# A change to a kernel

A Trainium2 kernel in Tile. Each change is traced through the code before it is run; then its result is given, and at the end why.

## The inputs

From the reference program:

~~~python
D_MODEL = 1024
BATCH = 1
SEQ = 2048
DEPTH = 2
N_MIXERS = 4
CONV_WIDTH = 3
CONV_DIM = D_MODEL
DIL_WINDOWS = (128, 512, 2048)
DIL_RATES = (1, 4, 16)
DIL_HEADS = 8
DIL_HEAD_DIM = D_MODEL // DIL_HEADS
DIL_DIM = DIL_HEADS * DIL_HEAD_DIM
SWA_HALF = 128
SWA_Q_HEADS = 16
SWA_KV_HEADS = 4
SWA_HEAD_DIM = 64
SWA_DIM = SWA_Q_HEADS * SWA_HEAD_DIM
DIFF_HEADS = 8
DIFF_HEAD_DIM = D_MODEL // (2 * DIFF_HEADS)
DIFF_DIM = DIFF_HEADS * 2 * DIFF_HEAD_DIM
Q_BLOCK = 128
ROPE_THETA = 10000.0
NORM_EPS = 1e-6
SUBLN_EPS = 1e-5
NEG_INF = -1e30
kernel_name = "hybrid_interleaved_bidir_encoder"
_drawn_inputs = setup_inputs
def setup_inputs(seed: int = 0) -> dict:
    key = jax.random.key(seed)
    ks = iter(jax.random.split(key, 32))
    nrm = lambda shape, s: jax.random.normal(next(ks), shape, jnp.float32) * s
    D = D_MODEL
    nA, nB, nC, nD = (_layers_of_type(t) for t in range(N_MIXERS))
    G = len(DIL_RATES)
    swa_in = 2 * SWA_DIM + 2 * SWA_KV_HEADS * SWA_HEAD_DIM
    return dict(
        x=nrm((BATCH, SEQ, D), 1.0),
        c=nrm((BATCH, D), 1.0),
        norm_g=1.0 + nrm((DEPTH, D), 0.02),
        w_mod=nrm((DEPTH, D, 3 * D), 0.5 * D ** -0.5),
        b_mod=nrm((DEPTH, 3 * D), 0.02),
        conv_w_in=nrm((nA, D, 4 * CONV_DIM), D ** -0.5),
        conv_k=nrm((nA, CONV_WIDTH, CONV_DIM), CONV_WIDTH ** -0.5),
        conv_w_out=nrm((nA, CONV_DIM, D), CONV_DIM ** -0.5),
        dil_w_in=nrm((nB, D, (2 * G + 2) * DIL_DIM), D ** -0.5),
        dil_w_out=nrm((nB, DIL_DIM, D), DIL_DIM ** -0.5),
        swa_w_in=nrm((nC, D, swa_in), D ** -0.5),
        swa_sink=nrm((nC, SWA_Q_HEADS), 1.0),
        swa_w_out=nrm((nC, SWA_DIM, D), SWA_DIM ** -0.5),
        diff_w_in=nrm((nD, D, 4 * DIFF_DIM), D ** -0.5),
        diff_lambda=nrm((nD, 4, DIFF_HEAD_DIM), 0.1),
        diff_subln_g=1.0 + nrm((nD, 2 * DIFF_HEAD_DIM), 0.02),
        diff_w_out=nrm((nD, DIFF_DIM, D), DIFF_DIM ** -0.5),
        final_g=1.0 + nrm((D,), 0.02),
    )
def setup_inputs(seed=0):
    import zlib
    import numpy as np
    out = dict(_drawn_inputs(seed))
    spreads = {}
    factors = {'norm_g': 5.216, 'final_g': 2.87}
    for name, (base, spread) in spreads.items():
        noise = np.random.default_rng([zlib.crc32(name.encode()), seed]).standard_normal(out[name].shape)
        drawn = base * np.exp(spread * noise) if base else spread * noise
        out[name] = __import__('jax').numpy.asarray(drawn.astype(out[name].dtype))
    for name, factor in factors.items():
        out[name] = (out[name] * factor).astype(out[name].dtype)
    return out
~~~

## The kernel

This version passes the check below.

~~~python
import itertools
import concourse.bass as bass
import concourse.tile as tile
from concourse import mybir
from concourse.masks import make_identity
F32 = mybir.dt.float32
F32R = mybir.dt.float32r
AF = mybir.ActivationFunctionType
ALU = mybir.AluOpType
AX = mybir.AxisListType
PSUM = bass.MemoryType.PSUM
DRAM = bass.MemoryType.DRAM
P = 128
S = 2048
D = 1024
KT = D // P
CH = 512
NCH = S // CH
NH = 8
NG = 3
RATES = (1, 4, 16)
EPS = 1e-6
SCALE = 128.0 ** -0.5
C_C, C_G, C_FG, C_B, C_K, C_END = 0, 8, 24, 32, 80, 104
def build(tc, nc, a):
    V, SC, G, PE, SY = nc.vector, nc.scalar, nc.gpsimd, nc.tensor, nc.sync
    const = tc.alloc_tile_pool(name="const", bufs=1)
    dram = tc.alloc_tile_pool(name="dram", bufs=1, space=DRAM)
    x1_d = [dram.tile([P, KT, CH], F32, name=f"x1_d{c}") for c in range(NCH)]
    q_d = [[dram.tile([P, S], F32, name=f"q_d{h}_{g}") for g in range(NG)] for h in range(NH)]
    k_d = [[dram.tile([P, S], F32, name=f"k_d{h}_{g}") for g in range(NG)] for h in range(NH)]
    z_d = [dram.tile([P, S], F32, name=f"z_d{h}") for h in range(NH)]
    v_d = [dram.tile([S, P], F32, name=f"v_d{h}") for h in range(NH)]
    y_d = [dram.tile([P, S], F32, name=f"y_d{h}") for h in range(NH)]
    st_d = [dram.tile([NG, 2 * S], F32, name=f"st_d{h}") for h in range(NH)]
    al_d = [dram.tile([NG, S], F32, name=f"al_d{h}") for h in range(NH)]
    sm = const.tile([P, C_END], F32, name="sm")
    SY.dma_start(out=sm, in_=a["small"])
    ident = const.tile([P, P], F32, name="ident")
    make_identity(nc, ident)
    ones = const.tile([P, P], F32, name="ones")
    V.memset(ones, 1.0)
    sc = const.tile([P, KT], F32, name="sc")
    SC.activation(out=sc, in_=sm[:, C_C:C_C + KT], func=AF.Silu)
    mod = const.tile([P, 48], F32, name="mod")
    amul = const.tile([P, 2 * KT], F32, name="amul")
    tl = const.tile([P, KT], F32, name="tl")
    small = const.tile([P, 8], F32, name="small")
    ps_mm = tc.alloc_tile_pool(name="ps_mm", bufs=7, space=PSUM)
    ps_s = tc.alloc_tile_pool(name="ps_s", bufs=1, space=PSUM)
    def mod_cols(pool, layer, j0, bufs, kb, on_pe=False, slots=None):
        n = 4 * P
        ps = ps_mm.tile([P, CH], F32, name="mm")
        acc = pool.tile([P, n], F32, name="macc", bufs=1)
        row = ps_s.tile([P, CH], F32, name="ss") if on_pe else None
        for k0 in range(0, KT, kb):
            w = next(slots) if slots else pool.tile([P, kb, n], F32, name="mw", bufs=bufs)
            SY.dma_start(out=w, in_=a["w_mod"][layer, k0 * P:(k0 + kb) * P, j0 * P:j0 * P + n]
                         .rearrange("(k p) n -> p k n", p=P))
            for i in range(kb):
                kt = k0 + i
                if on_pe:
                    PE.matmul(row[0:1, :], sc[:, kt:kt + 1], w[:, i, :], start=kt == 0, stop=kt == KT - 1)
                elif kt == 0:
                    V.tensor_scalar(out=acc, in0=w[:, i, :], scalar1=sc[:, 0:1], scalar2=None, op0=ALU.mult)
                else:
                    V.scalar_tensor_tensor(out=acc, in0=w[:, i, :], scalar=sc[:, kt:kt + 1], in1=acc,
                                           op0=ALU.mult, op1=ALU.add)
        col = layer * 24 + j0
        if on_pe:
            SC.copy(out=acc[0:1, :], in_=row[0:1, :])
            for j in range(4):
                PE.transpose(out=ps[:, j:j + 1], in_=acc[0:1, j * P:(j + 1) * P], identity=ident[0:1, 0:1])
            V.tensor_tensor(out=mod[:, col:col + 4], in0=ps[:, 0:4],
                            in1=sm[:, C_B + col:C_B + col + 4], op=ALU.add)
        else:
            for j in range(4):
                PE.transpose(out=ps[:, j * P:(j + 1) * P], in_=acc[:, j * P:(j + 1) * P], identity=ident)
            V.tensor_reduce(out=mod[:, col:col + 4], in_=ps.rearrange("p (j k) -> p j k", k=P),
                            op=ALU.add, axis=AX.X)
            V.tensor_tensor(out=mod[:, col:col + 4], in0=mod[:, col:col + 4],
                            in1=sm[:, C_B + col:C_B + col + 4], op=ALU.add)
        if 8 <= j0 < 16:
            o = layer * KT + j0 - 8
            V.scalar_tensor_tensor(out=amul[:, o:o + 4], in0=mod[:, col:col + 4], scalar=1.0,
                                   in1=sm[:, C_G + o:C_G + o + 4], op0=ALU.add, op1=ALU.mult)
    def load_w(w, raws, src, j0=0, eng=None):
        n = 1024 // src.shape[-1]
        for k0 in range(0, KT, n):
            raw = raws.tile([P, n, src.shape[-1]], F32, name="wraw", bufs=2)
            sl = slice(k0, k0 + n)
            cl = slice(j0, j0 + src.shape[-1])
            SY.dma_start(out=raw, in_=src[:, sl, :])
            SC.copy(out=w[:, 0, sl, cl], in_=raw)
            (eng or G).tensor_tensor(out=w[:, 1, sl, cl], in0=raw, in1=w[:, 0, sl, cl].bitcast(F32), op=ALU.subtract)
    def load_pair(wpool, s0, s1=None, eng=None):
        w = wpool.tile([P, 2, KT, 2 * P], F32R, name="w", bufs=2)
        load_w(w, wpool, s0)
        if s1 is not None:
            load_w(w, wpool, s1, P, eng)
        return w
    def gemm(ps, lhs, rhs, kts=range(KT), start=True, stop=True):
        n = len(kts)
        for i, kt in enumerate(kts):
            for j, (l, r) in enumerate(((0, 0), (0, 1), (1, 0))):
                PE.matmul(ps, lhs(l, kt), rhs(r, kt), start=start and i == 0 and j == 0,
                          stop=stop and i == n - 1 and j == 2)
    def w_of(w, j=0):
        return lambda l, kt: w[:, l, kt, j * P:(j + 1) * P]
    def h_of(slot, lo=0, n=None):
        hi = lo + (n or slot.shape[-1])
        return lambda r, kt: slot[:, r, kt, lo:hi]
    def split(hi, lo, src):
        SC.copy(out=hi, in_=src)
        V.tensor_tensor(out=lo, in0=src, in1=hi.bitcast(F32), op=ALU.subtract)
    def rstd_row(ps, var, r):
        V.tensor_scalar(out=var, in0=ps, scalar1=1.0 / D, scalar2=EPS, op0=ALU.mult, op1=ALU.add)
        SC.activation(out=r, in_=var, func=AF.Sqrt)
        V.reciprocal(out=r, in_=r)
        V.scalar_tensor_tensor(out=var, in0=var, scalar=-0.5, in1=r, op0=ALU.mult, op1=ALU.mult)
        V.tensor_tensor(out=var, in0=var, in1=r, op=ALU.mult)
        V.scalar_tensor_tensor(out=r, in0=var, scalar=1.5, in1=r, op0=ALU.add, op1=ALU.mult)
        return r
    def rstd_cols(sqs, new, r):
        n = r.shape[-1]
        nb = -(-n // P)
        m = n // nb
        ss = ps_s.tile([P, CH], F32, name="ss")
        for j in range(nb):
            for i, sq in enumerate(sqs):
                PE.matmul(ss[0:m, j:j + 1], sq[:, j * m:(j + 1) * m], ones[:, 0:1],
                          start=i == 0, stop=i == len(sqs) - 1)
        diag = new()
        var, rt = small[0:m, 0:nb], small[0:m, 4:4 + nb]
        V.tensor_scalar(out=var, in0=ss[0:m, 0:nb], scalar1=1.0 / D, scalar2=EPS, op0=ALU.mult, op1=ALU.add)
        SC.activation(out=rt, in_=var, func=AF.Sqrt)
        V.reciprocal(out=rt, in_=rt)
        V.scalar_tensor_tensor(out=var, in0=var, scalar=-0.5, in1=rt, op0=ALU.mult, op1=ALU.mult)
        V.tensor_tensor(out=var, in0=var, in1=rt, op=ALU.mult)
        V.scalar_tensor_tensor(out=rt, in0=var, scalar=1.5, in1=rt, op0=ALU.add, op1=ALU.mult)
        bc = ps_s.tile([P, CH], F32, name="ss")
        for j in range(nb):
            d = diag[0:m, j * m:(j + 1) * m]
            if j % 2:
                SC.activation(out=d, in_=ident[0:m, 0:m], func=AF.Copy, scale=rt[:, j:j + 1])
            else:
                V.tensor_scalar(out=d, in0=ident[0:m, 0:m], scalar1=rt[:, j:j + 1], scalar2=None, op0=ALU.mult)
            PE.matmul(bc[:, j * m:(j + 1) * m], ones[0:m, :], d, start=True, stop=True)
        SC.copy(out=r, in_=bc[:, 0:n])
        return r
    class SumSq:
        def __init__(self, pool, n, name="acc", bufs=1, row=True, new=None, acc=None, eng=None):
            self.pool, self.n, self.row = pool, n, row
            self.new = new or (lambda tag: pool.tile([P, CH], F32, name=tag, bufs=1)[:, 0:n])
            self.acc = acc if acc is not None else pool.tile([P, CH], F32, name=name, bufs=bufs)[:, 0:n]
            self.tags = ("sq", "var") if new is None else ("cg", "cv")
            self.count, self.eng = 0, eng or V
        def add(self, x):
            self.count += 1
            if self.count == 1:
                SC.activation(out=self.acc, in_=x, func=AF.Square)
                return
            self.sq = self.new(self.tags[0])
            SC.activation(out=self.sq, in_=x, func=AF.Square)
            if self.row or self.count < KT:
                self.eng.tensor_tensor(out=self.acc, in0=self.acc, in1=self.sq, op=ALU.add)
        def rstd(self, out=None, rpool=None, rname="rstd"):
            if out is None:
                out = (rpool or self.pool).tile([P, CH], F32, name=rname, bufs=1)[:, 0:self.n]
            if self.row:
                ps = ps_s.tile([P, CH], F32, name="ss")[:, 0:self.n]
                PE.matmul(ps, ones, self.acc, start=True, stop=True)
                return rstd_row(ps, self.new(self.tags[1]), out)
            return rstd_cols([self.acc, self.sq], lambda: self.new(self.tags[1]), out)
    def modulate(slot, xs, r, layer, kts=range(KT)):
        for kt in kts:
            x = xs(kt) if callable(xs) else xs[kt]
            o = layer * KT + kt
            am = amul[:, o:o + 1]
            sh = mod[:, layer * 24 + kt:layer * 24 + kt + 1]
            hi, lo = slot[:, 0, kt, :], slot[:, 1, kt, :]
            if kt % 2 == 0:
                V.scalar_tensor_tensor(out=x, in0=x, scalar=am, in1=r, op0=ALU.mult, op1=ALU.mult)
                SC.activation(out=hi, in_=x, func=AF.Identity, bias=sh)
                V.scalar_tensor_tensor(out=lo, in0=x, scalar=sh, in1=hi.bitcast(F32), op0=ALU.add, op1=ALU.subtract)
            else:
                G.tensor_tensor(out=x, in0=x, in1=r, op=ALU.mult)
                V.tensor_scalar(out=x, in0=x, scalar1=am, scalar2=sh, op0=ALU.mult, op1=ALU.add)
                SC.copy(out=hi, in_=x)
                G.tensor_tensor(out=lo, in0=x, in1=hi.bitcast(F32), op=ALU.subtract)
    def load_x1(pool, src, bufs):
        x = pool.tile([P, CH], F32, name="xk", bufs=bufs)[:, 0:src.shape[-1]]
        SY.dma_start(out=x, in_=src)
        return x
    def load_xs(pool, src, o, n, bufs):
        return [load_x1(pool, src[:, kt, o:o + n], bufs) for kt in range(KT)]
    def norm(pool, slot, xs, layer):
        n = slot.shape[-1]
        s = SumSq(pool, n)
        for x in xs:
            s.add(x)
        modulate(slot, xs, s.rstd(), layer)
    wp = tc.alloc_tile_pool(name="wp", bufs=2, side="right")
    hp = tc.alloc_tile_pool(name="hA", bufs=1, side="right")
    yp = tc.alloc_tile_pool(name="yp", bufs=2)
    def y_tile():
        return yp.tile([P, 2, KT, CH], F32R, name="y")
    rp = tc.alloc_tile_pool(name="rp", bufs=1)
    NA = 342
    hA = [hp.tile([P, 2, KT, NA], F32R, name="hA0")]
    xslots = iter([t[:, q, 0:NA] for t in [yp.tile([P, 16, CH], F32, name="y") for i in range(2)] for q in range(16)])
    stages = [hp.tile([P, 2, KT, NA], F32, name=f"hA{i}").rearrange("p l k n -> p (l k n)") for i in (2, 1)]
    wslots = itertools.cycle([st[:, i * 1024:(i + 1) * 1024].rearrange("p (k n) -> p k n", k=2)
                              for st in stages for i in range(5)])
    rA, xA = {}, {}
    def start_x(i):
        xA[i] = [next(xslots) for kt in range(KT)]
        for kt, x in enumerate(xA[i]):
            SY.dma_start(out=x, in_=a["x"][:, kt, i * NA:(i + 1) * NA])
    acc = []
    def prep(lp, i):
        def new(tag):
            return lp.tile([P, NA], F32, name=tag)
        if i:
            sq = SumSq(lp, NA, new=new, acc=acc[0])
            for x in xA[i]:
                sq.add(x)
            rA[i] = sq.rstd(next(xslots))
            hA.append(hp.tile([P, 2, KT, NA], F32R, name=f"hA{i}"))
            modulate(hA[i], xA[i], rA[i], 0)
            return
        start_x(0)
        mod_cols(lp, 0, 0, 2, 2, False, wslots)
        sq = SumSq(lp, NA, row=False, new=new, acc=next(xslots), eng=G)
        for x in xA[0]:
            sq.add(x)
        rA[0] = sq.rstd(next(xslots))
        mod_cols(lp, 0, 8, 2, 2, False, wslots)
        w = load_pair(wp, a["w0"][0], a["w0"][1])
        modulate(hA[0], xA[0], rA[0], 0, range(KT // 2))
        mod_cols(lp, 0, 12, 2, 2, True, wslots)
        mod_cols(lp, 0, 4, 2, 2, False, wslots)
        modulate(hA[0], xA[0], rA[0], 0, range(KT // 2, KT))
        start_x(1)
        acc.append(next(xslots))
        wz = load_pair(wp, a["w0"][2], a["w0"][3])
        start_x(2)
        return w, wz
    bgs = iter([(0, 16), (0, 20), (1, 0), (1, 4), (1, 8), (1, 12), (1, 16), (1, 20)])
    def in_proj(half, hs, ys):
        lp = tc.alloc_tile_pool(name=f"l0{half}", bufs=2)
        n_in = [NA] * 3 if half == 0 else [CH] * 2
        offs = [sum(n_in[:i]) for i in range(len(n_in))]
        tot, nt = sum(n_in), max(n_in)
        def conv_in(t, w, i):
            o, n = offs[i], n_in[i]
            pc = ps_mm.tile([P, CH], F32, name="mm")[:, 0:n]
            gemm(pc, w_of(w, 0), h_of(hs[i]))
            px = ps_mm.tile([P, CH], F32, name="mm")[:, 0:n]
            gemm(px, w_of(w, 1), h_of(hs[i]))
            cg = lp.tile([P, nt], F32, name="cg")[:, 0:n]
            SC.copy(out=cg, in_=pc)
            V.tensor_tensor(out=t[:, 1 + o:1 + o + n], in0=px, in1=cg, op=ALU.mult)
        def gates(w, i):
            n = min(n_in[i], S // 2 - offs[i])
            pz = ps_mm.tile([P, CH], F32, name="mm")[:, 0:n]
            gemm(pz, w_of(w, 0), h_of(hs[i], 0, n))
            pb = ps_mm.tile([P, CH], F32, name="mm")[:, 0:n]
            gemm(pb, w_of(w, 1), h_of(hs[i], 0, n))
            u = lp.tile([P, nt], F32, name="u", bufs=len(n_in))[:, 0:n]
            SC.activation(out=u, in_=pz, func=AF.Silu)
            V.tensor_tensor(out=u, in0=pb, in1=u, op=ALU.mult)
            return u
        def conv_out(e, t, u, i):
            o, n = offs[i], u.shape[-1]
            cv = lp.tile([P, nt], F32, name="cv")[:, 0:n]
            kc = [sm[:, C_K + q * KT + e:C_K + q * KT + e + 1] for q in range(3)]
            SC.activation(out=cv, in_=t[:, o:o + n], func=AF.Copy, scale=kc[0])
            V.scalar_tensor_tensor(out=cv, in0=t[:, o + 1:o + 1 + n], scalar=kc[1], in1=cv,
                                   op0=ALU.mult, op1=ALU.add)
            V.scalar_tensor_tensor(out=cv, in0=t[:, o + 2:o + 2 + n], scalar=kc[2], in1=cv,
                                   op0=ALU.mult, op1=ALU.add)
            V.tensor_tensor(out=cv, in0=cv, in1=u, op=ALU.mult)
            for c in range(2):
                lo, hi = max(o, c * CH), min(o + n, (c + 1) * CH)
                if lo < hi:
                    sl = slice(lo - c * CH, hi - c * CH)
                    split(ys[c][:, 0, e, sl], ys[c][:, 1, e, sl], cv[:, lo - o:hi - o])
        for e in range(KT):
            t = lp.tile([P, 1028], F32, name="t")
            if half or e:
                w = load_pair(wp, a["w0"][4 * e], a["w0"][4 * e + 1])
            if half == 0:
                V.memset(t[:, 0:1], 0.0)
            else:
                V.tensor_copy(out=t[:, 0:1], in_=tl[:, e:e + 1])
                V.memset(t[:, tot + 1:tot + 2], 0.0)
            if half == 0 and e == 0:
                w, wz = prep(lp, 0)
                us = []
                for i in range(len(n_in)):
                    if i < 2:
                        prep(lp, i + 1)
                    conv_in(t, w, i)
                    us.append(gates(wz, i))
                ys += [y_tile(), y_tile()]
                for i in range(len(n_in)):
                    conv_out(e, t, us[i], i)
            else:
                for i in range(len(n_in)):
                    conv_in(t, w, i)
                w = load_pair(wp, a["w0"][4 * e + 2], a["w0"][4 * e + 3])
                for i in range(len(n_in)):
                    conv_out(e, t, gates(w, i), i)
            if half == 0:
                V.tensor_copy(out=tl[:, e:e + 1], in_=t[:, S // 2:S // 2 + 1])
            if e % 2:
                mod_cols(lp, *next(bgs), 2, 1)
        lp.release()
    ys = []
    in_proj(0, hA, ys)
    hp.release()
    def wo0(pd):
        return load_pair(wp, a["wo0"][2 * pd], a["wo0"][2 * pd + 1], V)
    hp = tc.alloc_tile_pool(name="hB", bufs=2, side="right")
    op = tc.alloc_tile_pool(name="oA", bufs=1)
    hB = []
    ss = [SumSq(op, CH, f"acc{c}") for c in range(2)]
    for pd in range(KT // 2):
        w = wo0(pd)
        for c in range(2):
            for j in range(2):
                d = 2 * pd + j
                x = op.tile([P, CH], F32, name="xo", bufs=2)
                SY.dma_start(out=x, in_=a["x"][:, d, c * CH:(c + 1) * CH])
                ps = ps_mm.tile([P, CH], F32, name="mm")
                gemm(ps, w_of(w, j), h_of(ys[c]))
                V.scalar_tensor_tensor(out=x, in0=ps, scalar=mod[:, 16 + d:17 + d], in1=x,
                                       op0=ALU.mult, op1=ALU.add)
                SY.dma_start(out=x1_d[c][:, d, :], in_=x)
                ss[c].add(x)
        if pd < 2:
            s = hp.tile([P, 2, KT, CH], F32R, name="hB")
            norm(op, s, load_xs(op, a["x"], (pd + 2) * CH, CH, 9), 0)
            hB.append(s)
    r01 = [ss[c].rstd(None, rp, f"r{c}") for c in range(2)]
    op.release()
    ys = [y_tile(), y_tile()]
    in_proj(1, hB, ys)
    hp.release()
    hp = tc.alloc_tile_pool(name="hC", bufs=2, side="right")
    op = tc.alloc_tile_pool(name="oB", bufs=1)
    h1 = {}
    XB = 12
    w = None
    for c in (2, 3):
        xs = load_xs(op, a["x"], c * CH, CH, XB)
        ss = SumSq(op, CH, bufs=2)
        pds = range(KT // 2) if c == 2 else range(KT // 2 - 1, -1, -1)
        keep = {} if c == 2 else keep
        for i, pd in enumerate(pds):
            w = keep.pop(pd) if pd in keep else wo0(pd)
            if c == 2 and pd >= KT // 2 - 2:
                keep[pd] = w
            for j in range(2):
                d = 2 * pd + j
                ps = ps_mm.tile([P, CH], F32, name="mm")
                gemm(ps, w_of(w, j), h_of(ys[c - 2]))
                V.scalar_tensor_tensor(out=xs[d], in0=ps, scalar=mod[:, 16 + d:17 + d], in1=xs[d],
                                       op0=ALU.mult, op1=ALU.add)
                SY.dma_start(out=x1_d[c][:, d, :], in_=xs[d])
                ss.add(xs[d])
            if c == 2 and i in (0, 2):
                cc = i // 2
                h1[cc] = hp.tile([P, 2, KT, CH], F32R, name="hC")
                modulate(h1[cc], lambda kt: load_x1(op, x1_d[cc][:, kt, :], XB), r01[cc], 1)
        r = ss.rstd()
        h1[c] = y_tile()
        modulate(h1[c], xs, r, 1)
    def z_part(w, pr, cs):
        for c in cs:
            for j in range(2):
                ps = ps_mm.tile([P, CH], F32, name="mm")
                gemm(ps, w_of(w, j), h_of(h1[c]))
                zs = op.tile([P, CH], F32, name="xk", bufs=XB)
                SC.activation(out=zs, in_=ps, func=AF.Silu)
                SY.dma_start(out=z_d[2 * pr + j][:, c * CH:(c + 1) * CH], in_=zs)
    wz = [load_pair(wp, a["wz"][0], a["wz"][1]), load_pair(wp, a["wz"][2], a["wz"][3])]
    z_part(wz[0], 0, (0, 1, 2))
    z_part(wz[1], 1, (0, 1, 2))
    z_part(wz[0], 0, (3,))
    z_part(wz[1], 1, (3,))
    for pr in (2, 3):
        z_part(load_pair(wp, a["wz"][2 * pr], a["wz"][2 * pr + 1]), pr, range(NCH))
    op.release()
    rp.release()
    ps_s.release()
    ps_mm.release()
    ps_mm = tc.alloc_tile_pool(name="ps_mm1", bufs=5, space=PSUM)
    ps_q = tc.alloc_tile_pool(name="ps_q", bufs=3, space=PSUM, side="right")
    l1 = tc.alloc_tile_pool(name="l1", bufs=1, side="right")
    cos = l1.tile([P, S], F32, name="cos")
    sin = l1.tile([P, S], F32, name="sin")
    SY.dma_start(out=cos, in_=a["cos"])
    SY.dma_start(out=sin, in_=a["sin"])
    l1v = tc.alloc_tile_pool(name="l1v", bufs=1, side="right")
    for p in range(NCH):
        w = load_pair(wp, a["wv"][p])
        for c in range(NCH):
            vt = l1v.tile([P, 4, 2 * P], F32, name="vt", bufs=2)
            for tb in range(0, 4, 2):
                ps = ps_mm.tile([P, CH], F32, name="mm")
                for j in range(2):
                    gemm(ps[:, j * 2 * P:(j + 1) * 2 * P], h_of(h1[c], (tb + j) * P, P),
                         lambda l, kt: w[:, l, kt, :])
                SC.copy(out=vt[:, tb:tb + 2, :].rearrange("p t n -> p (t n)"), in_=ps)
            for j in range(2):
                SY.dma_start(out=v_d[2 * p + j][c * CH:(c + 1) * CH, :].rearrange("(t q) e -> q t e", q=P),
                             in_=vt[:, :, j * P:(j + 1) * P])
    l1v.release()
    l1r = tc.alloc_tile_pool(name="l1r", bufs=2, side="right")
    LAG = 38
    UN = 24
    EARLY = 14
    HP = 400
    def qk_chunk(w, Rs, r, c):
        n = CH // r
        cs = slice(c * CH, (c + 1) * CH)
        for j in range(2):
            ps = ps_mm.tile([P, CH], F32, name="mm")
            gemm(ps, w_of(w, j), h_of(h1[c]))
            sw = l1r.tile([P, CH], F32, name="sw", bufs=1)
            SC.copy(out=sw[0:64], in_=ps[64:128])
            SC.copy(out=sw[64:128], in_=ps[0:64])
            m1 = l1r.tile([P, CH], F32, name="m1", bufs=1)
            V.tensor_tensor(out=m1, in0=ps, in1=cos[:, cs], op=ALU.mult)
            G.tensor_tensor(out=sw, in0=sw, in1=sin[:, cs], op=ALU.mult)
            V.tensor_tensor(out=Rs[j].rearrange("p (r j) -> p j r", r=r)[:, c * n:(c + 1) * n, :],
                            in0=m1.rearrange("p (j r) -> p j r", r=r),
                            in1=sw.rearrange("p (j r) -> p j r", r=r), op=ALU.add)
    def qk_store(Rs, hd, g):
        SY.dma_start(out=q_d[hd][g], in_=Rs[0])
        SY.dma_start(out=k_d[hd][g], in_=Rs[1])
    for hd in range(NH):
        for g in range(NG):
            u = (hd * NG + g) * 2
            w = load_pair(wp, a["wqk"][u], a["wqk"][u + 1])
            Rs = [l1r.tile([P, S], F32, name=f"R{j}", bufs=1) for j in range(2)]
            cs = (3, 2, 0, 1)
            if (hd, g) == (NH - 1, NG - 1):
                cs = (3, 2)
            for c in cs:
                qk_chunk(w, Rs, RATES[g], c)
            if len(cs) == NCH:
                qk_store(Rs, hd, g)
    yp.release()
    mk = tc.alloc_tile_pool(name="mk", bufs=1)
    qkp = tc.alloc_tile_pool(name="qkp", bufs=2)
    prA = tc.alloc_tile_pool(name="prA", bufs=EARLY)
    mask = mk.tile([P, 3 * P], F32, name="mask")
    SY.dma_start(out=mask, in_=a["mask"])
    NB = (16, 4, 1)
    stats, qk, prs, als, vts, zts, Os, po_now, aqs, pts = {}, {}, {}, {}, {}, {}, {}, {}, {}, {}
    def block(g, b):
        res, i = divmod(b, NB[g])
        base = res * (S // RATES[g])
        if g == 2:
            return base, base, [(P, b)], mask[:, 2 * P:3 * P]
        first, last = i == 0, i == NB[g] - 1
        vi = i if g == 0 else 4 * i + res
        parts = [(64 if first else P, vi), (64 if last else P, vi + (1 if g == 0 else 4))]
        return base + i * P, base + max(0, i * P - 64), parts, mask[:, 64 if first else 0:192 if last else 256]
    def dma(**kw):
        return tc.keep_in_program_order(SY.dma_start(**kw))
    def load_qk(hd, g, u):
        if u == 0:
            qk[hd, g] = [qkp.tile([P, S], F32, name=n) for n in ("q", "k")]
            dma(out=qk[hd, g][0], in_=q_d[hd][g])
            dma(out=qk[hd, g][1], in_=k_d[hd][g])
    def pass1(hd, g, u):
        if u == 0 and g == 0:
            stats[hd] = mk.tile([P, NG, 32], F32, name="stat", bufs=2)
        q, k = qk[hd, g]
        stat = stats[hd]
        pq = ps_q.tile([P, 2, 2 * P], F32, name="pq")
        i = (24 * hd + 8 * g + u) % (LAG + 1)
        pr = (prA if i < EARLY else prB).tile([P, 2, 2 * P], F32, name="pr", bufs=EARLY if i < EARLY else LAG + 1 - EARLY)
        prs[hd, g, u] = pr
        for j in range(2):
            b = 2 * u + j
            q0, k0, parts, mask_ap = block(g, b)
            n = sum(m for m, _ in parts)
            cm, cl = (b, 16 + b) if g == 0 else (b // 4 * 8 + b % 4, b // 4 * 8 + 4 + b % 4) if g == 1 else (2 * b, 2 * b + 1)
            m_ap, l_ap = stat[:, g, cm:cm + 1], stat[:, g, cl:cl + 1]
            PE.matmul(pq[:, j, 0:n], q[:, q0:q0 + P], k[:, k0:k0 + n], start=True, stop=True)
            V.tensor_tensor_reduce(out=pr[:, j, 0:n], in0=pq[:, j, 0:n], in1=mask_ap,
                                   scale=-SCALE, scalar=3.0e38, op0=ALU.add, op1=ALU.min, accum_out=m_ap)
            SC.activation(out=pr[:, j, 0:n], in_=pr[:, j, 0:n], func=AF.Exp, scale=-1.0, bias=m_ap, accum_out=l_ap)
    def exchange_a(hd):
        stat = stats.pop(hd)
        pst = ps_t.tile([P, 4, P], F32, name="pt").rearrange("p a q -> p (a q)")
        PE.transpose(out=pst[0:96, 0:P], in_=stat.rearrange("p g c -> p (g c)"), identity=ident)
        sT = at.tile([96, P], F32, name="aQ", bufs=1)
        SC.copy(out=sT[0:32].rearrange("p (r a) -> p r a", r=16),
                in_=pst[0:32, 0:P].rearrange("p (a r) -> p r a", r=16))
        SC.copy(out=sT[32:64].rearrange("p (b a) -> p b a", b=4),
                in_=pst[32:64, 0:P].rearrange("p (a b) -> p b a", b=4))
        SC.copy(out=sT[64:96], in_=pst[64:96, 0:P])
        for g, n in ((0, 16), (1, 4), (2, 1)):
            dma(out=st_d[hd][g].rearrange("(b q a) -> q b a", b=n, q=32),
                         in_=sT[32 * g:32 * g + 32].rearrange("p (b a) -> p b a", b=n))
    def exchange_l(hd):
        aqs[hd] = at.tile([16, NG, 2, P], F32, name="al", bufs=1)
        dma(out=aqs[hd], in_=st_d[hd].rearrange("g (r s a) -> r g s a", s=2, a=P))
    def exchange_b(hd):
        al = aqs.pop(hd)
        ex, l = al[:, :, 0, :], al[:, :, 1, :]
        nm = at.tile([16, 1, P], F32, name="nm", bufs=1)
        V.tensor_tensor(out=nm[:, 0], in0=ex[:, 0], in1=ex[:, 1], op=ALU.min)
        V.tensor_tensor(out=nm[:, 0], in0=nm[:, 0], in1=ex[:, 2], op=ALU.min)
        V.tensor_tensor(out=ex, in0=nm.broadcast_to([16, NG, P]), in1=ex, op=ALU.subtract)
        SC.activation(out=ex, in_=ex, func=AF.Exp)
        V.tensor_tensor(out=l, in0=l, in1=ex, op=ALU.mult)
        V.tensor_tensor(out=nm[:, 0], in0=l[:, 0], in1=l[:, 1], op=ALU.add)
        V.tensor_tensor(out=nm[:, 0], in0=nm[:, 0], in1=l[:, 2], op=ALU.add)
        V.reciprocal(out=nm[:, 0], in_=nm[:, 0])
        V.tensor_tensor(out=ex, in0=ex, in1=nm.broadcast_to([16, NG, P]), op=ALU.mult)
        dma(out=al_d[hd].rearrange("g (r a) -> r g a", a=P), in_=ex)
    def exchange_c(hd):
        aT = at.tile([16, NG, P], F32, name="aT", bufs=1)
        for g, n in ((0, 16), (1, 4), (2, 1)):
            dma(out=aT[:, g, :].rearrange("p (b a) -> p b a", b=n),
                         in_=al_d[hd][g].rearrange("(b q a) -> q b a", b=n, q=16))
        aQ = at.tile([16, 2, P], F32, name="aQ", bufs=1)
        G.tensor_copy(out=aQ[:, 0, :].rearrange("p (a r) -> p r a", r=16),
                      in_=aT[:, 0, :].rearrange("p (r a) -> p r a", r=16))
        G.tensor_copy(out=aQ[:, 1, :].rearrange("p (a b) -> p b a", b=4),
                      in_=aT[:, 1, :].rearrange("p (b a) -> p b a", b=4))
        aqs[hd] = (aQ, aT)
    def exchange_d(hd):
        aQ, aT = aqs.pop(hd)
        pa = ps_t.tile([P, 4, P], F32, name="pt").rearrange("p a q -> p (a q)")
        for g in range(NG):
            PE.transpose(out=pa[:, 16 * g:16 * g + 16], in_=aQ[:, g, :] if g < 2 else aT[:, 2, :],
                         identity=ident[0:16, 0:16])
        als[hd] = at.tile([P, NG * 16], F32, name="alq")
        V.tensor_copy(out=als[hd], in_=pa[:, 0:48])
    def load_v(hd, g, u):
        if u:
            return
        vt = at.tile([P, 20, P], F32, name="v")
        vd = v_d[hd]
        if g == 0:
            dma(out=vt[0:64, 0, :], in_=vd[0:64, :])
            dma(out=vt[:, 1:16, :], in_=vd[64:S - 64, :].rearrange("(j q) e -> q j e", q=P))
            dma(out=vt[0:64, 16, :], in_=vd[S - 64:S, :])
        elif g == 1:
            va = vt.rearrange("p (j c) e -> p j (c e)", c=4)
            dma(out=va[0:64, 0, :], in_=vd[0:256, :].rearrange("(q c) e -> q (c e)", c=4))
            dma(out=va[:, 1:4, :], in_=vd[256:S - 256, :].rearrange("(j q c) e -> q j (c e)", q=P, c=4))
            dma(out=va[0:64, 4, :], in_=vd[S - 256:S, :].rearrange("(q c) e -> q (c e)", c=4))
        else:
            dma(out=vt[:, 0:16, :], in_=vd.rearrange("(q c) e -> q c e", c=16))
        vts[hd, g] = vt
    def scale(hd, g, u):
        pr, al = prs[hd, g, u], als[hd]
        for j in range(2):
            b = 2 * u + j
            n = sum(m for m, _ in block(g, b)[2])
            eng = G if j == 0 and u % 2 == 0 else V
            eng.tensor_scalar(out=pr[:, j, 0:n], in0=pr[:, j, 0:n], scalar1=al[:, 16 * g + b:16 * g + b + 1],
                              scalar2=None, op0=ALU.mult)
    def flip(hd, g, u):
        pr = prs.pop((hd, g, u))
        pt = ps_t.tile([P, 4, P], F32, name="pt")
        ptS = at.tile([P, 4, P], F32, name="ptS", bufs=3)
        half, i = None, 0
        for j in range(2):
            o = 0
            for m, _ in block(g, 2 * u + j)[2]:
                PE.transpose(out=pt[0:m, i, :], in_=pr[:, j, o:o + m], identity=ident)
                if m < P:
                    half = i
                o += m
                i += 1
        lo, hi = (1 if half == 0 else 0), (i - 1 if half == i - 1 else i)
        if u % 3 == 0:
            V.tensor_copy(out=ptS[:, lo:hi, :], in_=pt[:, lo:hi, :])
        else:
            SC.copy(out=ptS[:, lo:hi, :], in_=pt[:, lo:hi, :])
        if half is not None:
            SC.copy(out=ptS[0:64, half, :], in_=pt[0:64, half, :])
        pts[hd, g, u] = ptS
    def apply(hd, g, u):
        if u == 0 and g == 0:
            Os[hd] = at.tile([P, S], F32, name="O")
        vt, ptS = vts[hd, g], pts.pop((hd, g, u))
        if u % 2 == 0:
            po_now[0] = ps_o.tile([P, 4, P], F32, name="po")
        po = po_now[0]
        i = 0
        for j in range(2):
            b = 2 * u + j
            parts = block(g, b)[2]
            for ci, (m, vc) in enumerate(parts):
                PE.matmul(po[:, b % 4, :], vt[0:m, vc, :], ptS[0:m, i, :], start=ci == 0, stop=ci == len(parts) - 1)
                i += 1
        if u % 2 == 0:
            return
        b4 = 2 * (u - 1)
        O = Os[hd]
        src = po.rearrange("p b q -> p (b q)")
        if g == 0:
            SC.copy(out=O[:, b4 * P:(b4 + 4) * P], in_=src)
        else:
            n = 4 // NB[g]
            dst = O.rearrange("p (j r) -> p r j", r=RATES[g])[:, b4 // NB[g]:b4 // NB[g] + n, :]
            V.tensor_tensor(out=dst, in0=src.rearrange("p (r j) -> p r j", r=n), in1=dst, op=ALU.add)
    def z_load(hd, c):
        zts[hd, c] = at.tile([P, CH], F32, name="zt")
        dma(out=zts[hd, c], in_=z_d[hd][:, c * CH:(c + 1) * CH])
    def gate_y(hd, c):
        O, zt = Os[hd], zts.pop((hd, c))
        cs = slice(c * CH, (c + 1) * CH)
        eng = V if c == 0 or hd == NH - 1 else G
        eng.tensor_tensor(out=O[:, cs], in0=O[:, cs], in1=zt, op=ALU.mult)
        if c == 0:
            split(y0[:, 0, hd, :], y0[:, 1, hd, :], O[:, cs])
        if c == NCH - 1:
            G.dma_start(out=y_d[hd], in_=O)
    order = [(hd, g, u) for hd in range(NH) for g in range(NG) for u in range(8)]
    def stream(t):
        units = ((load_qk, -7), (load_v, LAG - 5), (scale, LAG - 3), (flip, LAG), (apply, LAG + 1))
        heads = [(exchange_a, 0), (exchange_l, 1), (exchange_b, 3), (exchange_c, 6), (exchange_d, 11)]
        for c in range(NCH):
            heads.append((lambda hd, c=c: gate_y(hd, c), LAG + 3 + c))
        for c in range(NCH):
            heads.append((lambda hd, c=c: z_load(hd, c), LAG + 1 + c))
        if 0 <= t < len(order):
            pass1(*order[t])
        for what, lag in heads:
            k = t - (UN - 1) - lag
            if k >= 0 and k % UN == 0 and k // UN < NH:
                if what in (exchange_a, exchange_b, exchange_d):
                    with tc.high_priority(HP):
                        what(k // UN)
                else:
                    what(k // UN)
        for what, lag in units:
            if 0 <= t - lag < len(order):
                what(*order[t - lag])
    t = -7
    for c, j in ((0, 0), (0, 1), (1, 0), (1, 1)):
        if j == 0:
            qk_chunk(w, Rs, RATES[NG - 1], c)
        for _ in range(12 if t < 0 else 3):
            if t < EARLY:
                stream(t)
                t += 1
    qk_store(Rs, NH - 1, NG - 1)
    l1r.release()
    l1.release()
    hp.release()
    wp.release()
    ps_mm.release()
    sl2 = tc.alloc_tile_pool(name="sl2", bufs=1, side="right")
    at = tc.alloc_tile_pool(name="at", bufs=2, side="right")
    prB = tc.alloc_tile_pool(name="prB", bufs=1, side="right")
    ps_t = tc.alloc_tile_pool(name="ps_t", bufs=3, space=PSUM)
    ps_o = tc.alloc_tile_pool(name="ps_o", bufs=2, space=PSUM)
    y0 = sl2.tile([P, 2, KT, CH], F32R, name="y0")
    for t in range(t, len(order)):
        stream(t)
    ps_q.release()
    ps_m = tc.alloc_tile_pool(name="ps_m", bufs=3, space=PSUM, side="right")
    def wo1(d):
        if d < 4:
            w = qkp.tile([P, 2, KT, P], F32R, name="q" if d % 2 else "k")
        else:
            w = wp3.tile([P, 2, KT, P], F32R, name="wo", bufs=4)
        load_w(w, at if d < 4 else wp3, a["wo1"][d], 0, V if d % 2 or d > 3 else G)
        return w
    def load_y(slot, c):
        for kt in range(KT):
            yt = load_x1(xp, y_d[kt][:, c * CH:(c + 1) * CH], 12)
            split(slot[:, 0, kt, :], slot[:, 1, kt, :], yt)
    wos = [wo1(d) for d in range(4)]
    early = []
    for t in range(len(order), len(order) + LAG + 7):
        stream(t)
        d, m = divmod(t - len(order), 4)
        if m == 3 and d < 3:
            ps = ps_m.tile([P, CH], F32, name="mo")
            gemm(ps, w_of(wos[d]), h_of(y0), range(KT - 2), stop=False)
            early.append(ps)
        if t == len(order) + LAG:
            prB.release()
            prA.release()
            xp = tc.alloc_tile_pool(name="xp", bufs=12)
            wp3 = tc.alloc_tile_pool(name="wp3", bufs=4)
            xs0 = load_xs(xp, x1_d[0], 0, CH, 12)
            wos.append(wo1(4))
            wos.append(wo1(5))
    for kt in (KT - 2, KT - 1):
        for d in range(3):
            gemm(early[d], w_of(wos[d]), h_of(y0), [kt], start=False, stop=kt == KT - 1)
    at.release()
    ps_o.release()
    ps_t.release()
    ps_m2 = tc.alloc_tile_pool(name="ps_m2", bufs=4, space=PSUM)
    ps_s = tc.alloc_tile_pool(name="ps_s2", bufs=1, space=PSUM)
    o1 = tc.alloc_tile_pool(name="o1", bufs=2, side="right")
    wos.append(wo1(6))
    wos.append(wo1(7))
    def out_chunk(c, lo, n, y, pre=(), xs=None):
        xs = xs or load_xs(xp, x1_d[c], lo, n, 12)
        ss = SumSq(o1, n, bufs=2, row=lo == 0)
        for d in range(KT):
            if d < len(pre):
                ps = pre[d]
            else:
                ps = ps_m2.tile([P, CH], F32, name="mo2")[:, 0:n]
                gemm(ps, w_of(wos[d]), h_of(y, lo, n))
            V.scalar_tensor_tensor(out=xs[d], in0=ps, scalar=mod[:, 40 + d:41 + d], in1=xs[d],
                                   op0=ALU.mult, op1=ALU.add)
            ss.add(xs[d])
        r = ss.rstd()
        for d in range(KT):
            V.scalar_tensor_tensor(out=xs[d], in0=xs[d], scalar=sm[:, C_FG + d:C_FG + d + 1],
                                   in1=r, op0=ALU.mult, op1=ALU.mult)
            SY.dma_start(out=a["out"][:, d, c * CH + lo:c * CH + lo + n], in_=xs[d])
    out_chunk(0, 0, CH, y0, early, xs0)
    for c in range(1, NCH):
        y = o1.tile([P, 2, KT, CH], F32R, name="y1", bufs=2)
        load_y(y, c)
        for lo, n in ([(0, CH)] if c < NCH - 1 else [(0, CH // 2), (CH // 2, CH // 2)]):
            out_chunk(c, lo, n, y)
    for p_ in (o1, wp3, xp, sl2, qkp, mk, ps_s, ps_m2, ps_m, dram, const):
        p_.release()
def kernel(x, c, norm_g, w_mod, b_mod, conv_w_in, conv_k, conv_w_out, dil_w_in, dil_w_out,
           swa_w_in, swa_sink, swa_w_out, diff_w_in, diff_lambda, diff_subln_g, diff_w_out, final_g):
    import numpy as np
    import concourse.bacc as bacc
    from concourse.bass_utils import run_bass_kernel_spmd
    con = np.ascontiguousarray
    x, c, norm_g, w_mod, b_mod = (np.asarray(t) for t in (x, c, norm_g, w_mod, b_mod))
    conv_w_in, conv_k, conv_w_out = (np.asarray(t) for t in (conv_w_in, conv_k, conv_w_out))
    dil_w_in, dil_w_out, final_g = (np.asarray(t) for t in (dil_w_in, dil_w_out, final_g))
    def tiles(w, n=P):
        return con(w.reshape(KT, P, -1, n).transpose(2, 1, 0, 3))
    arrays = {}
    arrays["x"] = con(x[0].reshape(S, KT, P).transpose(2, 1, 0))
    cols = np.concatenate([c.reshape(-1, P), norm_g.reshape(-1, P), final_g.reshape(-1, P),
                           b_mod.reshape(-1, P), conv_k.reshape(-1, P)], axis=0)
    arrays["small"] = con(cols.T)
    arrays["w_mod"] = con(w_mod)
    wi = tiles(conv_w_in[0]).reshape(4, KT, P, KT, P)
    arrays["w0"] = con(wi[[1, 2, 3, 0]].transpose(1, 0, 2, 3, 4)).reshape(4 * KT, P, KT, P)
    arrays["wo0"] = tiles(conv_w_out[0])
    wd = tiles(dil_w_in[0])
    wq = wd[0:24].reshape(NG, NH, P, KT, P)
    wk = wd[24:48].reshape(NG, NH, P, KT, P)
    arrays["wqk"] = con(np.stack([wq, wk], axis=2).transpose(1, 0, 2, 3, 4, 5)).reshape(48, P, KT, P)
    arrays["wv"] = tiles(con(dil_w_in[0][:, 6144:7168]), 2 * P)
    arrays["wz"] = con(wd[56:64])
    arrays["wo1"] = tiles(dil_w_out[0])
    inv = (10000.0 ** (-np.arange(0, P, 2, dtype=np.float64) / P)).astype(np.float32)
    ang = np.arange(S, dtype=np.float32)[:, None] * inv[None, :]
    cs, sn = np.cos(ang).T, np.sin(ang).T
    arrays["cos"] = con(np.concatenate([cs, cs], axis=0))
    arrays["sin"] = con(np.concatenate([-sn, sn], axis=0))
    qi = np.arange(P)[:, None]
    ki = np.arange(P)[None, :]
    band = lambda off: np.where(np.abs(ki + off - qi) <= 64, 0.0, -1e30).astype(np.float32)
    left, right, mid = band(-64), band(64), band(0)
    first = np.where(ki < 64, mid, np.float32(-1e30))
    last = np.where(ki >= 64, mid, np.float32(-1e30))
    arrays["mask"] = con(np.concatenate([left, right, mid], axis=1))
    nc = bacc.Bacc("TRN2", target_bir_lowering=False, num_devices=1)
    aps = {}
    for n, v in arrays.items():
        aps[n] = nc.dram_tensor(f"in_{n}", v.shape, F32, kind="ExternalInput").ap()
    aps["out"] = nc.dram_tensor("out", (P, KT, S), F32, kind="ExternalOutput").ap()
    with tile.TileContext(nc) as tc:
        build(tc, nc, aps)
    r = run_bass_kernel_spmd(nc, [{f"in_{n}": v for n, v in arrays.items()}], core_ids=[0])
    out = np.asarray(r.results[0]["out"]).reshape(P, KT, S)
    return con(out.transpose(2, 1, 0)).reshape(1, S, D)
~~~

## The check

Each version is built for the chip and then run in the instruction-level simulator with its race detector on. The run must end, and the outputs must be finite and agree with the reference within bounds. A version can fail by a data race, a semaphore race, a deadlock, NaN or inf, wrong values, a read of memory that it has not written, or a refusal by the build. The simulator fills memory that was never written with NaN and refuses most reads of bytes that still belong to an earlier tile. Tile gives a tile its slot at its first write; tiles of one tag take their slots in the order in which the code first writes them, while other ready work may be reordered; a deadlock over slots is found when the kernel is built.

## Change 1, to the kernel above

~~~diff
--- before.py
+++ after.py
@@ -67,23 +67,25 @@
                     V.scalar_tensor_tensor(out=acc, in0=w[:, i, :], scalar=sc[:, kt:kt + 1], in1=acc,
                                            op0=ALU.mult, op1=ALU.add)
         col = layer * 24 + j0
-        if on_pe:
-            SC.copy(out=acc[0:1, :], in_=row[0:1, :])
-            for j in range(4):
-                PE.transpose(out=ps[:, j:j + 1], in_=acc[0:1, j * P:(j + 1) * P], identity=ident[0:1, 0:1])
-            V.tensor_tensor(out=mod[:, col:col + 4], in0=ps[:, 0:4],
-                            in1=sm[:, C_B + col:C_B + col + 4], op=ALU.add)
-        else:
-            for j in range(4):
-                PE.transpose(out=ps[:, j * P:(j + 1) * P], in_=acc[:, j * P:(j + 1) * P], identity=ident)
-            V.tensor_reduce(out=mod[:, col:col + 4], in_=ps.rearrange("p (j k) -> p j k", k=P),
-                            op=ALU.add, axis=AX.X)
-            V.tensor_tensor(out=mod[:, col:col + 4], in0=mod[:, col:col + 4],
-                            in1=sm[:, C_B + col:C_B + col + 4], op=ALU.add)
-        if 8 <= j0 < 16:
-            o = layer * KT + j0 - 8
-            V.scalar_tensor_tensor(out=amul[:, o:o + 4], in0=mod[:, col:col + 4], scalar=1.0,
-                                   in1=sm[:, C_G + o:C_G + o + 4], op0=ALU.add, op1=ALU.mult)
+        def finish():
+            if on_pe:
+                SC.copy(out=acc[0:1, :], in_=row[0:1, :])
+                for j in range(4):
+                    PE.transpose(out=ps[:, j:j + 1], in_=acc[0:1, j * P:(j + 1) * P], identity=ident[0:1, 0:1])
+                V.tensor_tensor(out=mod[:, col:col + 4], in0=ps[:, 0:4],
+                                in1=sm[:, C_B + col:C_B + col + 4], op=ALU.add)
+            else:
+                for j in range(4):
+                    PE.transpose(out=ps[:, j * P:(j + 1) * P], in_=acc[:, j * P:(j + 1) * P], identity=ident)
+                V.tensor_reduce(out=mod[:, col:col + 4], in_=ps.rearrange("p (j k) -> p j k", k=P),
+                                op=ALU.add, axis=AX.X)
+                V.tensor_tensor(out=mod[:, col:col + 4], in0=mod[:, col:col + 4],
+                                in1=sm[:, C_B + col:C_B + col + 4], op=ALU.add)
+            if 8 <= j0 < 16:
+                o = layer * KT + j0 - 8
+                V.scalar_tensor_tensor(out=amul[:, o:o + 4], in0=mod[:, col:col + 4], scalar=1.0,
+                                       in1=sm[:, C_G + o:C_G + o + 4], op0=ALU.add, op1=ALU.mult)
+        return finish
     def load_w(w, raws, src, j0=0, eng=None):
         n = 1024 // src.shape[-1]
         for k0 in range(0, KT, n):
@@ -230,16 +232,19 @@
             modulate(hA[i], xA[i], rA[i], 0)
             return
         start_x(0)
-        mod_cols(lp, 0, 0, 2, 2, False, wslots)
+        f0 = mod_cols(lp, 0, 0, 2, 2, False, wslots)
         sq = SumSq(lp, NA, row=False, new=new, acc=next(xslots), eng=G)
         for x in xA[0]:
             sq.add(x)
         rA[0] = sq.rstd(next(xslots))
-        mod_cols(lp, 0, 8, 2, 2, False, wslots)
+        f0()
+        mod_cols(lp, 0, 8, 2, 2, False, wslots)()
+        f12 = mod_cols(lp, 0, 12, 2, 2, True, wslots)
         w = load_pair(wp, a["w0"][0], a["w0"][1])
         modulate(hA[0], xA[0], rA[0], 0, range(KT // 2))
-        mod_cols(lp, 0, 12, 2, 2, True, wslots)
-        mod_cols(lp, 0, 4, 2, 2, False, wslots)
+        f4 = mod_cols(lp, 0, 4, 2, 2, False, wslots)
+        f12()
+        f4()
         modulate(hA[0], xA[0], rA[0], 0, range(KT // 2, KT))
         start_x(1)
         acc.append(next(xslots))
@@ -315,7 +320,7 @@
             if half == 0:
                 V.tensor_copy(out=tl[:, e:e + 1], in_=t[:, S // 2:S // 2 + 1])
             if e % 2:
-                mod_cols(lp, *next(bgs), 2, 1)
+                mod_cols(lp, *next(bgs), 2, 1)()
         lp.release()
     ys = []
     in_proj(0, hA, ys)
~~~

### Trace

1. The diff, hunk by hunk.
- `mod_cols`: the tail (row copy, transposes into `ps`, reduce or add into `mod`, `amul` update) moves into a closure `finish`, which is returned. The tiles involved are `ps` (tag "mm", PSUM, 7 slots), `acc` (tag "macc", `bufs=1`) and `row` (tag "ss", `bufs=1`).
- `prep`, first part: the finish for j0=0 now runs after `rA[0]`. The j0=8 call is finished at once.
- `prep`, second part: the j0=12 call (`on_pe=True`) moves ahead of `load_pair` and the first `modulate`. The j0=4 call follows that `modulate`, and then come `f12()` and `f4()`.
- `in_proj`: `mod_cols(lp, *next(bgs), 2, 1)()` finishes at once.

2. Closure variables. `finish` reads `acc`, `row`, `ps`, `col`, `layer`, `j0` and `on_pe`, all locals of its own `mod_cols` call. No later call rebinds them, so `f12` keeps j0=12 and `f4` keeps j0=4. `o = layer * KT + j0 - 8` is local to `finish`. For j0=12, `col` is 12 and `o` is 4, as before. This closes.

3. Background calls. `on_pe` defaults to False, and the trailing `()` runs the tail directly after its accumulation. Code order is the same as before the change, for all eight entries of `bgs`. This closes.

4. `f0`. The accumulation writes `acc0` with eight Vector operations, the first being `V.tensor_scalar(out=acc, in0=w[:, i, :], scalar1=sc[:, 0:1]...)`. Then `SumSq` and `rstd` run. They take `lp` tags "cg" and "cv", `next(xslots)`, `small` and two "ss" tiles, and touch neither "macc" nor "mm". `f0()` then writes the first "mm" tile, reads `acc0` and fills `mod[:, 0:4]`. Does another "macc" tile come to its first write while `acc0` still has reads to come? The next one is the j0=8 accumulation, whose code follows `f0()`. No crossing, so this closes.

5. j0=8. Accumulation and finish are adjacent. `acc8` is first written after the last read of `acc0`, and it gets the slot once the `f0` transposes are done. Its tail writes `mod[:, 8:12]` and `amul[:, 0:4]`. The first-half `modulate` reads `amul[:, 0..3]` and `mod[:, 0..3]`. The writers are this tail and `f0()`, both earlier in code. This closes.

6. Row tile of j0=12. `row` is first written by `PE.matmul(row[0:1, :], ..., start=kt == 0, ...)`, with the one "ss" slot free after `SC.copy(out=r, in_=bc[:, 0:n])` in `rstd_cols`. It is held until `SC.copy(out=acc[0:1, :], in_=row[0:1, :])` in `f12()`. Between them come `load_pair`, four modulate steps and j0=4, which has `row = None`. No other "ss" tile is first written in that span. By itself the long hold is harmless, provided that the copy can run.

7. Stage slots. j0=0, 8, 12 and 4 each take four entries of `wslots`, sixteen in all over ten slots. Calls 12 and 4 keep their relative order. The tiles named `hA1` and `hA2` are replaced by F32R tiles only in `prep(lp, 1)` and `prep(lp, 2)`, after all these uses. Reuse inside a stage tile is ordered by the accesses. This closes.

8. The "macc" slot across `f12` and `f4`. In the j0=12 call, `acc = pool.tile([P, n], F32, name="macc", bufs=1)` only names a tile. The `on_pe` branch of the loop writes `row`, never `acc`. So `acc12` has no slot when the call returns. Its first write is `SC.copy(out=acc[0:1, :], ...)` inside `f12()`.
The j0=4 call runs before `f12()` and writes `acc4` at kt=0. In code order the first writes of "macc" are therefore `acc0`, `acc8`, `acc4`, `acc12`. The single slot goes to `acc4` ahead of `acc12`.

9. When is `acc4` released? Its last readers are the four transposes in `f4()`: `PE.transpose(out=ps[:, j * P:(j + 1) * P], in_=acc[:, j * P:(j + 1) * P], identity=ident)`. These come after `f12()` in code. So the copy into `acc12` must wait for transposes that are written later than it.
Can those transposes be taken ahead? Their input `acc4` depends on `w` and `sc` only, and `ident` is ready. Other ready work may be reordered, so code position on PE alone does not decide it. Their output is the next thing to examine.

10. The output is `ps4`, tag "mm". Neither `ps12` nor `ps4` is written before its finish. `ps12` is first written by `PE.transpose(out=ps[:, j:j + 1], in_=acc[0:1, ...], identity=ident[0:1, 0:1])` in `f12()`, and `ps4` by the transposes in `f4()`. First writes of one tag go in code order, so `ps4` cannot be first written before `ps12`, even though seven "mm" slots exist and most are free.
The chain is:
- the copy into `acc12` needs the "macc" slot, which `acc4` holds;
- `acc4` leaves after the `f4` transposes into `ps4`;
- the first write of `ps4` must follow the first write of `ps12`;
- the first write of `ps12` reads `acc12`, so it needs the copy.
That is a closed cycle. Free "mm" slots do not open it, because the bar is order and not room.

11. Could the former order have formed it? There the j0=12 tail was complete before `acc4` was first written: "macc" order 12 then 4, "mm" order 12 then 4, the same in both tags. Now "macc" has 4 before 12 while "mm" has 12 before 4. The inversion is new. No priority setting is in force here; `tc.high_priority` appears only in `stream`.

12. Remaining places. The second-half `modulate` reads `amul[:, 4..7]` from `f12()` and `mod[:, 4..7]` from `f4()`, both earlier in code, so the values would be right if the tails ran. No operand shape or engine changes: the row copy is ScalarE from PSUM to SBUF, the transposes are TensorE into PSUM, and the reduce is VectorE with one PSUM input. No new tag or larger tile appears, so space is unchanged.

13. Weighing. The only fault is the slot cycle of steps 8 to 10. It rests on the one "macc" slot and on the order of first writes within "mm", and both hold on every schedule. It would be met while slots are assigned, before any value is computed. The forecast is a deadlock found at build.

Verdict before the run: it deadlocks (chance of passing: 5 in 100).

### Result

The version deadlocked.

~~~text
DeadlockException: Deadlock detected!
Tile t_1249 (needed by I-1259, InstMemset from kernel.py::299) is waiting for a slot of tag 't' (without tag= or offset=, a tile's tag is its name) of pool 'l00' (bufs=2); all of that tag's slots are held by t_193, t_855.
Tile macc_288 (needed by I-339, InstTensorCopy from kernel.py::72) is waiting for a slot of tag 'macc' (without tag= or offset=, a tile's tag is its name) of pool 'l00' (bufs=1); all of that tag's slots are held by macc_326.
Tile ss_413 (needed by I-414, InstMatmult from kernel.py::174) is waiting for a slot of tag 'ss' (without tag= or offset=, a tile's tag is its name) of pool 'ps_s' (bufs=1); all of that tag's slots are held by ss_289.
Tile wraw_1026 (needed by I-1027, InstDMACopy from kernel.py::95) is waiting for a slot of tag 'wraw' (without tag= or offset=, a tile's tag is its name) of pool 'wp' (bufs=2); all of that tag's slots are held by wraw_857, wraw_861.
Tile w_856 (needed by I-859, InstTensorCopy from kernel.py::96) is waiting for a slot of tag 'w' (without tag= or offset=, a tile's tag is its name) of pool 'wp' (bufs=2); all of that tag's slots are held by w_302, w_374.
Tile mw_1225 (needed by I-1226, InstDMACopy from kernel.py::58) is waiting for a slot of tag 'mw' (without tag= or offset=, a tile's tag is its name) of pool 'l00' (bufs=2); all of that tag's slots are held by mw_1219, mw_1222.
If the tiles on a line above must be live at the same time, raise bufs= for their tag or give some of them another tag.
  line 789, in kernel: with tile.TileContext(nc) as tc:
~~~

## Trying a fix

Steps 8 to 10 found this fault: macc_288, needed by I-339, is the tile of the j0=12 call, macc_326 that of the j0=4 call, and ss_289 is the held row. A repair can give "macc" and "mm" one order; swapping the two finishes needs no space.

~~~diff
--- before.py
+++ after.py
@@ -244,6 +244,6 @@
         modulate(hA[0], xA[0], rA[0], 0, range(KT // 2))
         f4 = mod_cols(lp, 0, 4, 2, 2, False, wslots)
+        f4()
         f12()
-        f4()
         modulate(hA[0], xA[0], rA[0], 0, range(KT // 2, KT))
         start_x(1)
~~~

With `f4()` first, both "macc" and "mm" take j0=4 before j0=12, so the `f4` transposes wait for nothing in `f12` and free the slot for the row copy. The row stays in the one "ss" slot slightly longer, but no other "ss" tile is first written before `f12()`. Values and space are unchanged: the two tails write disjoint columns of `mod`, before the second-half `modulate` reads them. A hidden second cycle is the small remaining risk. Chance of passing: 94 in 100.

The patched version passed the check.

The pass confirms that one order for "macc" and "mm" opens the cycle; the patched version was not run on a chip. The patch cures the fault for the check and keeps `f0()` and `f12()` deferred; `f4()` now runs directly after its own accumulation. It gives up the j0=12 tail coming before the j0=4 tail: its copy waits for the `f4` transposes. `bufs=1` of "macc" is another place to mend; two slots, 2 KiB more per partition, were not tested.

## Why change 1 failed

The deciding rule, stated with the check, is that Tile gives a tile its slot at its first write and that tiles of one tag are first written in code order. A cycle can therefore pass through a tag that has free slots. No "mm" line is printed, so that edge rests on the rule. Before the change, each tail was finished before the next call's first write, which kept both tags in one order.

On a chip. The build stops while the instructions are being ordered, so no program exists and nothing reaches a chip.

The trace in hindsight. The forecast was right. Steps 8 to 10 decided it: "The single slot goes to `acc4` ahead of `acc12`" is what the message bears out. Step 6 left the long hold of `row` as harmless if the copy could run; the message shows that it could not, and the pass of the patched version, which still holds `row` across the j0=4 call, bears the condition out. Step 10's "mm" order rests on the stated rule and not on a printed line. The pass, with both finishes in the order of the "macc" first writes, fits it.

To carry over. When the tail of a helper is deferred past another call of it, list for each tag the order of first writes in both calls, since a branch may first write its tile only in the tail. If a tag whose slots are all held has one order and another tag on the same chain has the opposite order, spare slots in the second tag do not open the cycle.
